# Two-layer modulated trunk with attention, recurrent mixers and an MLP

A Trainium2 kernel in Tile, and a series of changes to it. Each change is traced through the code, then its result is given.

The kernel runs 640 tokens as five tiles of 128 through two layers, each with a mixer, an output projection, a normalisation and an eight-group MLP. The weights other than the modulation's and `gla_w2` arrive in `wraw` tiles, and each is split into a high and a low `F32R` part so that three matmuls per product recover precision. PE runs its instructions in the order in which the code traces them, while an `Order` object runs side chains such as `norm` and `finish` between `gemm` steps, according to a simulated clock. Matmul results go to PSUM tiles of the tags `acc` and `s`; most SBUF intermediates share the 44 slots of tag `g`. Tile derives the semaphores and slot waits from the traced reads and writes.

## The inputs

The reference program's inputs, by name, type and shape:

~~~text
x_prompt: float32 [1, 128, 1024]
x_sample: float32 [1, 512, 1024]
c: float32 [1, 1024]
state_ret: float32 [1, 1, 2, 4, 64, 128]
cache_diff_k: float32 [1, 1, 4, 2, 128, 64]
cache_diff_v: float32 [1, 1, 4, 128, 128]
cache_swa_k: float32 [1, 1, 2, 128, 64]
cache_swa_v: float32 [1, 1, 2, 128, 64]
state_gla: float32 [1, 1, 2, 4, 64, 128]
c_ctx: float32 [1024]
w_mod: float32 [2, 1024, 6144]
b_mod: float32 [2, 6144]
ln_g: float32 [2, 2, 1024]
ln_b: float32 [2, 2, 1024]
w_in_even: float32 [1, 1024, 3072]
w_out_even: float32 [1, 1024, 1024]
ret_decay: float32 [1, 2, 4]
diff_lam: float32 [1, 4, 64]
w_in_odd: float32 [1, 1024, 2336]
w_out_odd: float32 [1, 1024, 1024]
swa_sink: float32 [1, 8]
gla_w2: float32 [1, 2, 16, 256]
gla_b: float32 [1, 2, 256]
w_ff1: float32 [2, 1024, 4096]
w_ff2: float32 [2, 4096, 1024]
~~~

## The kernel

This version passes the check below. Parts that the changes do not touch are left out, as marked.

~~~python
from contextlib import ExitStack
import numpy as np
import concourse.bass as bass
import concourse.tile as tile
from concourse import mybir
from concourse._compat import with_exitstack
F32 = mybir.dt.float32
F32R = mybir.dt.float32r
I32 = mybir.dt.int32
AF = mybir.ActivationFunctionType
ALU = mybir.AluOpType
AX = mybir.AxisListType
PSUM = bass.MemoryType.PSUM
DRAM = bass.MemoryType.DRAM
P = 128
NT = 5
TOK = NT * P
D = 1024
KT = 8
HN = 320
ALPHA = 4.0 ** 0.25
LAM_INIT = 0.2
EPS = 1e-5
QS = 0.125
SLOT = 648
UW = 1024
NEG = -1e30
NSLOT = 44
NRAW = 3
EARLY = (0, 2, 5, 8, 8)
TURN = (0, 2, 1, 3, 4)
NSPL = 5
DEC0, DEC = 0.0, 2.0
MOD_SPACE = (4.0, 3.6)
LO_POOL = 0
DRS = False
UPD = 30.0
WD = 3
WS = 2
MRAW = 3
NSMALL = 4
C_ID = 0
C_RC = C_ID + 128
C_RS = C_RC + 256
C_SW = C_RS + 256
C_KP = C_SW + 256
C_ALL = C_KP + 2
R_DF, R_DB, R_MF, R_MB, R_ALL = 0, 128, 256, 384, 512
V_C = 0
V_CC = 8
V_G = 16
V_B = 48
V_GB = 80
V_BM = 84
V_ALL = V_BM + 96
def _consts():
# ... lines 57 to 84 left out
    for n in range(1, 7):
        L = 64 >> n
        g[:, 64 * n - 64:64 * n] = (j // (2 * L) == q // (2 * L)) & (j // L != q // L)
    return c, r, r2, g
EVEN = ["QK0", "V01", "QK1", "V23", "QK2", "RQK0", "QK3", "RV0", "RQK1", "RV1", "RG0", "RG1"]
ODD = ["SKVG", "GQK0", "GV0", "SQ0", "GQK1", "GV1", "SQ1", "GR0", "GR1"]
OUT_TILES = [[4, 5, 6, 7, 0, 1, 2, 3], [4, 5, 0, 1, 6, 7, 2, 3]]
TABLES = {AF.Exp: 0, AF.Tanh: 0, AF.Sqrt: 1, AF.Ln: 2}
class Op:
    def __init__(self, queue, time, lag, early, deps):
        self.queue, self.time, self.lag, self.early, self.deps, self.end = queue, time, lag, early, deps, None
        self.start, self.after, self.due, self.table = None, [], early, None
# ... lines 97 to 103 left out
class Order:
    def __init__(self, background, follow):
        self.now = 0.0
        self.follow = follow
        self.chains = []
        self.background = background
        self.queues, self.free, self.last = {}, {}, {}
        self.uses = {}
        self.step = []
        self.rings = {}
        self.slots = {}
        self.ring_of, self.first, self.latest = {}, {}, {}
        self.taken = []
        self.fifo = False
        self.table = None
# ... lines 119 to 136 left out
    def meet(x, y):
        return any(a < d and c < b for a, b in x for c, d in y)
    def over(self, op):
        return op.end is not None and op.end <= self.now
    def deps(self, reads, writes):
# ... lines 142 to 151 left out
    def note(self, op, reads, writes):
        for aps, w in ((reads, False), (writes, True)):
            for ap in aps:
                n, p0, p1, runs = self.box(ap)
                self.uses.setdefault(n, []).append((p0, p1, runs, w, op))
    def issue(self, engine, time, reads, writes, lag=0.1):
        op = Op(engine, time, lag, self.now, self.deps(reads, writes))
        op.due = self.now
# ... lines 160 to 176 left out
    def simulate(self, to):
# ... lines 178 to 200 left out
        return True
    def pass_to(self, time):
        self.now = max(self.now, time)
        while self.simulate(self.now):
            pass
    def wait(self, op):
        while op.end is None:
            assert self.simulate(1e30)
        self.pass_to(op.end)
    def product(self, time, reads, out):
        for op in self.deps(reads, [out]):
            if op.deps is not None:
# ... lines 213 to 234 left out
    def reuse(self, ring, size, tile):
        self.ring_of[tile.tensor.name] = ring
        r = self.slots.setdefault(ring, [])
        r.append(tile.tensor.name)
        if len(r) > size:
            old = r.pop(0)
            self.uses[r[-1]] = [(0, P, [(0, 1 << 30)], True, x[4]) for x in self.uses.get(old, ()) if not self.over(x[4])]
    def begin(self):
        self.step = []
    def give(self):
        for x in self.taken:
            x[1] = True
        self.taken = []
    def spawn(self, gen, after=None):
        c = [gen, [], self.now, None]
        if after is None:
            c[1] = self.step[:]
        else:
            c[2] += after
        self.chains.append(c)
# ... lines 255 to 281 left out
    def idle(self):
        self.pass_to(self.now + 0.1)
    def gemm(self, step, cond=None):
        while self.run_ready() or (cond is not None and not cond()):
            if not any(self.ready(c) for c in self.chains) and cond is not None and not cond():
                self.idle()
        self.begin()
        self.background()
        self.begin()
        step()
        self.give()
# ... lines 293 to 297 left out
    def __init__(self, engine, name, order, fixed, rates):
        self.engine, self.name, self.order, self.fixed, self.rates = engine, name, order, fixed, rates
# ... lines 300 to 313 left out
    def __init__(self, order, width):
        self.order, self.width, self.active, self.todo = order, width, 0, []
    def add(self, gens):
        self.todo += gens
        self.fill()
# ... lines 319 to 327 left out
def trunk_kernel(ctx: ExitStack, tc: tile.TileContext, io: dict, layers: int = 2, stop: str = ""):
    nc = tc.nc
    ctx.enter_context(tc.manual_schedule(engines={mybir.EngineType.PE}))
    const = ctx.enter_context(tc.tile_pool(name="const", bufs=1))
    hpool = ctx.enter_context(tc.tile_pool(name="hpool", bufs=4))
    gpool = ctx.enter_context(tc.tile_pool(name="gpool", bufs=NSLOT))
    mtmp = ctx.enter_context(tc.tile_pool(name="mtmp", bufs=1))
    mraw = ctx.enter_context(tc.tile_pool(name="mraw", bufs=MRAW))
    wraw = ctx.enter_context(tc.tile_pool(name="wraw", bufs=NRAW))
    wspl = ctx.enter_context(tc.tile_pool(name="wspl", bufs=NSPL))
    small = ctx.enter_context(tc.tile_pool(name="small", bufs=NSMALL))
    dram = ctx.enter_context(tc.tile_pool(name="dram", bufs=1, space=DRAM))
    ps_acc = ctx.enter_context(tc.tile_pool(name="ps_acc", bufs=4, space=PSUM))
    ps_s = ctx.enter_context(tc.tile_pool(name="ps_s", bufs=2, space=PSUM))
    uid = [0]
    def nm(s):
        uid[0] += 1
        return f"{s}_{uid[0]}"
    def slot(s):
        t = gpool.tile([P, SLOT], F32, tag="g", name=nm(s))
        order.ring_of[t.tensor.name] = "g"
        return t
    def sm(s, shape):
        tag = "s" + "x".join(map(str, shape[1:]))
        t = small.tile(shape, F32, tag=tag, name=nm(s))
        order.reuse(tag, NSMALL, t)
        return t
    def acc(s, keep=False):
        t = ps_acc.tile([P, 512], F32, tag="acc", name=nm(s))
        order.take("acc", 4, t, keep)
        return t
    def pss(s, keep=False):
        t = ps_s.tile([P, 1024], F32, tag="s", name=nm(s))
        order.take("s", 2, t, keep)
        return t
    def load(dst, src):
        n = int(np.prod(dst.shape)) * 4
        op = order.issue("dma", n / 360e3, [src], [dst], 2.0)
        nc.sync.dma_start(dst, src)
        return op
    def follow(op, last):
        if last is not None:
            tc.add_manual_dep(op.ins, last.ins.name, mybir.DependencyInfo(
# ... lines 371 to 375 left out
    def mm(o, a, b, pair=False, **kw):
# ... lines 377 to 383 left out
        order.product(c / 2400.0 + 0.002, [a, b], o)
    def warm(o, n):
        for _ in range(n):
            mm(o, ident, ident, start=True, stop=True)
# ... lines 388 to 392 left out
    def tcol(t):
        return slice(P * t, P * t + P)
    cst = const.tile([P, C_ALL], F32, name="cst")
    vec = const.tile([P, V_ALL], F32, name="vec")
# ... lines 397 to 399 left out
    eps_t = const.tile([P, 1], F32, name="eps_t")
    dve.memset(eps_t, EPS)
    ones = const.tile([P, 128], F32, name="ones")
    cs = const.tile([P, KT, 32], F32, name="cs")
# ... lines 404 to 410 left out
    class Unit:
        def __init__(self, src, kt, n, own=False):
            self.src, self.kt, self.n, self.own = src, kt, n, own
        def load(self):
            tot = self.kt * self.n
            self.raw = wraw.tile([P, UW], F32, tag="wraw", name=nm("wraw"))
            order.reuse("wraw", NRAW, self.raw)
            self.there = load(self.raw[:, :tot], self.src)
        def split(self):
            tot = self.kt * self.n
            raw, self.raw = self.raw, None
            if self.own:
                self.hs, self.ls = [], []
                for k in range(0, self.kt, 2):
                    c = slice(k * self.n, min(k + 2, self.kt) * self.n)
                    w = c.stop - c.start
                    h, l_ = slot("whs")[:, :w].bitcast(F32R), slot("wls")[:, :w].bitcast(F32R)
                    act.copy(h, raw[:, c])
                    vec_tt(l_, raw[:, c], h.bitcast(F32), op=ALU.subtract)
                    self.hs.append(h)
                    self.ls.append(l_)
                self.time = order.step[-1]
                return
            hi = wspl.tile([P, UW], F32R, tag="whi", name=nm("whi"))
            lo = wspl.tile([P, UW], F32R, tag="wlo", name=nm("wlo"))
            order.reuse("whi", NSPL, hi)
            order.reuse("wlo", NSPL, lo)
            act.copy(hi[:, :tot], raw[:, :tot])
            vec_tt(lo[:, :tot], raw[:, :tot], hi[:, :tot].bitcast(F32), op=ALU.subtract)
            self.time = order.step[-1]
            self.hi = hi[:, :tot].rearrange("p (k n) -> p k n", k=self.kt)
            self.lo = lo[:, :tot].rearrange("p (k n) -> p k n", k=self.kt)
    class Piece:
        def __init__(self, units):
            self.units = units
            self.where = [(u, k) for u in units for k in range(u.kt)]
        @staticmethod
        def part(u, tiles, j, s):
            return tiles[j // 2].rearrange("p (k n) -> p k n", n=u.n)[:, j % 2, s]
        def hi(self, k, s=slice(None)):
            u, j = self.where[k]
            return self.part(u, u.hs, j, s) if u.own else u.hi[:, j, s]
        def lo(self, k, s=slice(None)):
            u, j = self.where[k]
            return self.part(u, u.ls, j, s) if u.own else u.lo[:, j, s]
    mods, cols = {}, {}
    class ModChunk:
        def __init__(self, l, c):
            self.l, self.c, self.raw = l, c, {}
        def load(self, k):
            self.raw[k] = mraw.tile([P, 512], F32, tag="mraw", name=nm("wmod"))
            order.reuse("mraw", MRAW, self.raw[k])
            load(self.raw[k], io["w_mod"][self.l, self.c, k])
        def step(self, k):
            raw = self.raw.pop(k)
            if k == KT - 2:
                self.b = slot("brow")
                src = io["b_mod"][self.l, 512 * self.c:512 * self.c + 512].rearrange("(e n) -> e n", e=2)
                for e in range(2):
                    load(self.b[64 * e:64 * e + 64, :256], src[e].partition_broadcast(64))
            if k == 0:
                self.A = [slot("moda"), slot("moda")]
            a0, a1 = (a[:, :512] for a in self.A)
            if k == 0:
                act.activation(a0, raw, AF.Copy, scale=cs[:, k, 0:1])
                pool.tensor_scalar(a1, raw, cs[:, k, 1:2], 0.0, op0=ALU.mult, op1=ALU.add)
            else:
                if self.l == 0:
                    tmp = mtmp.tile([P, 512], F32, tag="modp", name=nm("modp"))
                    order.reuse("modp", 1, tmp)
                    act.activation(tmp, raw, AF.Copy, scale=cs[:, k, 0:1])
                    pool.tensor_tensor(a0, a0, tmp, op=ALU.add)
                else:
                    stt(a0, raw, cs[:, k, 0:1], a0, op0=ALU.mult, op1=ALU.add)
                pool.tensor_scalar(raw, raw, cs[:, k, 1:2], 0.0, op0=ALU.mult, op1=ALU.add)
                pool.tensor_tensor(a1, a1, raw, op=ALU.add)
            if k == KT - 1:
                order.spawn(self.finish())
        def finish(self):
            l, a = self.l, self.c % 2
            kind = self.c // 2
            yield 10.0
            if a == 0:
                mods[l, kind] = dram.tile([2, 2, 512], F32, name=nm("mrow"))
            ps = acc("modps")
            b = self.b
            for j in range(4):
                mm(ps[32 * j:32 * j + 32, :256], ones[:, 0:32], self.A[j % 2][:, 256 * (j // 2):256 * (j // 2) + 256],
                   start=True, stop=True)
            dve.tensor_tensor(b[:, :256], ps[:, :256], b[:, :256], op=ALU.add)
            for r in range(2):
                load(mods[l, kind][r, a, :].rearrange("(e n) -> e n", e=2), b[32 * r:32 * r + 65:64, :256])
            if kind not in (2, 5):
                if a == 0:
                    cols[l, kind] = const.tile([P, 8, 2], F32, name=nm("mcol"))
                for r in range(2):
                    load(cols[l, kind][:, 4 * a:4 * a + 4, r], mods[l, kind][r, a, :].rearrange("(b p) -> p b", p=P))
            done.add(("mod", l, self.c))
            yield 0.0
# ... lines 510 to 512 left out
    rank = {}
    def add_piece(key, us):
        pieces[key] = Piece(us)
        for u in us:
            rank[id(u)] = len(units)
            units.append(u)
# ... lines 519 to 527 left out
    for l in range(layers):
        if l == 1:
            add_piece((1, "SKVG"), [Unit(io["w_odd0"][:, 288 * a:288 * b], b - a, 288)
                                    for a, b in ((0, 3), (3, 6), (6, 8))])
            for n, kname in enumerate(ODD[1:]):
                add_piece((1, kname), [Unit(io["w_odd"][n, u], 4, 256) for u in range(2)])
        for h in range(2):
            for n in range(4):
                add_piece((l, "O", h, n), [Unit(io["w_out"][l, h, n], 4, 256)])
        for g in range(8):
            for n in range(2):
                add_piece((l, "1", 2 * g + n), [Unit(io["w_1"][l, 2 * g + n, u], 4, 256, g + n == 0) for u in range(2)])
            for n in range(2):
                add_piece((l, "2", g, n), [Unit(io["w_2"][l, g, n, u], 2, 512) for u in range(2)])
    pos = [0, 0, 0]
    mod_steps = []
    for l, kinds in ((0, (2, 3, 4, 5)), (1, range(6))):
# ... lines 545 to 548 left out
                    mod_steps += [(chunk, k) for k in range(KT)]
    mod_left = [0.0, 96 if layers > 1 else 0]
    mod_hold = [False]
    split_hold = [False]
    def load_unit():
        units[pos[2]].load()
        pos[2] += 1
    def split_unit():
        if pos[0] == pos[2]:
            load_unit()
        units[pos[0]].split()
        pos[0] += 1
    def mod_step():
        chunk, k = mod_steps.pop(0)
        if k not in chunk.raw:
            chunk.load(k)
        for c, j in mod_steps[:MRAW - 1]:
            if j not in c.raw:
                c.load(j)
        chunk.step(k)
    def background():
        saved = order.step
        held = sum(not u.own for u in units[pos[1]:pos[0]])
        if not split_hold[0] and pos[0] < pos[2] and (units[pos[0]].own or held < NSPL) and order.over(units[pos[0]].there):
            split_unit()
        if pos[2] < min(pos[0] + NRAW, len(units)) and (pos[2] < NRAW or order.over(units[pos[2] - NRAW].time)):
            load_unit()
        for _ in range(2):
            if len(mod_steps) > mod_left[1] and order.now > mod_left[0] and not mod_hold[0]:
                mod_left[0] = max(mod_left[0], order.now - 8.0) + MOD_SPACE[len(mod_steps) <= 96]
                order.begin()
                mod_step()
        order.step = saved
    def need_mods(l, kinds):
        while not all(("mod", l, 2 * c + a) in done for c in kinds for a in range(2)):
            if not order.run_ready():
                if len(mod_steps) > mod_left[1]:
                    order.begin()
                    mod_step()
                order.idle()
# ... lines 589 to 594 left out
    class FT:
        def __init__(self, s):
            self.h = [hpool.tile([P, 4, TOK], F32R, tag="h", name=nm(s + "h")) for _ in range(2)]
            self.l = [hpool.tile([P, 4, TOK], F32R, tag="h", name=nm(s + "l")) for _ in range(2)]
        def hi(self, k, c):
            return self.h[k // 4][:, k % 4, c]
        def lo(self, k, c):
            return self.l[k // 4][:, k % 4, c]
    class Cat:
        def __init__(self):
            self.h, self.l = {}, {}
        def put(self, k, parts):
            self.h[k] = slot("cath")[:, :TOK].bitcast(F32R)
            self.l[k] = slot("catl")[:, :TOK].bitcast(F32R)
            for c, src in parts:
                act.copy(self.h[k][:, c], src)
                vec_tt(self.l[k][:, c], src, self.h[k][:, c].bitcast(F32), op=ALU.subtract)
    def gemm_tok(ps, hi, lo, w, n, ks, t, o=0):
        c = tcol(t)
        for a, k in enumerate(ks):
# ... lines 615 to 618 left out
    def gemm_feat(o, ft, w, f0, c):
        fs = slice(f0, f0 + 128)
        for k in range(KT):
            mm(o, w.hi(k, fs), ft.hi(k, c), start=(k == 0), stop=False)
            mm(o, w.hi(k, fs), ft.lo(k, c), start=False, stop=False)
            mm(o, w.lo(k, fs), ft.hi(k, c), start=False, stop=(k == KT - 1))
    halves = (slice(0, HN), slice(HN, TOK))
    def two(ps2):
        return ps2.rearrange("p (a b) -> p a b", a=2)[:, :, :HN]
    def two2(x):
        return x.rearrange("p (a b) -> p a b", a=2)
    def project(key, ft, post, n=256, cond=None):
        for t in range(NT):
            def step():
                w = use(key)
                ps = acc("proj")
                gemm_tok(ps, ft.hi, ft.lo, w, n, range(KT), t)
                post(t, ps)
            order.gemm(step, cond and (lambda: cond(t)))
    def project_feat(key, ft, post):
        for f in range(2):
            for half in range(2):
                def step():
                    w = use(key)
                    ps = acc("fproj")
                    gemm_feat(ps[:, :HN], ft, w, 128 * f, halves[half])
                    post(f, slice(HN * half, HN * half + HN), ps[:, :HN])
                order.gemm(step)
    def later(f, after=None):
        def gen():
            f()
            yield 0.0
        order.spawn(gen(), after)
    def rsqrt(v, shape, iters=3):
        y = sm("rsq", shape)
        a = sm("rsqa", shape)
        dve.tensor_scalar(y.bitcast(I32), v.bitcast(I32), 1, None, op0=ALU.logical_shift_right)
        dve.tensor_scalar(y.bitcast(I32), y.bitcast(I32), -1.0, float(0x5F3759DF), op0=ALU.mult, op1=ALU.add)
        for _ in range(iters):
            vec_tt(a, y, y, op=ALU.mult)
            stt(a, a, -0.5, v, op0=ALU.mult, op1=ALU.mult)
            stt(y, a, 1.5, y, op0=ALU.add, op1=ALU.mult)
        return y
    X, Y = {}, {}
    def bc_row(dst, src):
        load(dst, src.partition_broadcast(P))
    def gate_rows(l, i):
        rows = []
        for r in range(2):
            rows.append([])
            for a in range(2):
                t = slot("gate")
                bc_row(t[:, :512], mods[l, 2 + 3 * i][r, a, :])
                rows[r].append(t)
        return rows
    def ln_rows(l, i):
        rows = []
        for src in (io["ln_g"], io["ln_b"]):
            rows.append([])
            for a in range(2):
                t = slot("lnrow")
                bc_row(t[:, :512], src[l, i, 512 * a:512 * a + 512])
                rows[-1].append(t)
        return rows
    def norm_cols(l, i):
# ... lines 684 to 687 left out
        A = const.tile([P, 8, 2], F32, name=nm("A"))
        B = const.tile([P, 8, 2], F32, name=nm("B"))
# ... lines 690 to 693 left out
        return A, B
    def gated(t, a, ps, rows, first, c=slice(0, 512)):
        g = rows[1 if t == 0 else 0][a][:, c]
        tmp = slot("tmp")[:, c]
# ... lines 698 to 703 left out
    def rebuild(t, a, rows, op=None):
        x = X[t][a][:, :512]
        pool.tensor_tensor(x, x, rows[0][a][:, :512], op=ALU.mult)
        if op is not None:
            order.step[-1].deps.append(op)
            tc.add_manual_dep(order.step[-1].ins, op.ins.name, mybir.DependencyInfo(
                mybir.DependencyClass.Sync, mybir.DependencyReason.DATA), reason="later")
        pool.tensor_tensor(x, x, rows[1][a][:, :512], op=ALU.add)
    def summed(t, a, ps, g, rows):
        if g == 0:
            if a == 0:
                Y[t] = [slot("y"), slot("y")]
            act.copy(Y[t][a][:, :512], ps)
            return
        y, x = Y[t][a][:, :512], X[t][a][:, :512]
        vec_tt(y, ps, y, op=ALU.add)
        if g == 6:
            pool.tensor_tensor(y, y, rows[1 if t == 0 else 0][a][:, :512], op=ALU.mult)
            stt(x, x, ALPHA, y, op0=ALU.mult, op1=ALU.add)
    def norm(t, rows, ft, A, B, final, key, xd=None):
        cuts = [(0, 0, 512), (1, 0, 512)] if t < NT - 1 else [(0, 0, 256), (0, 256, 512), (1, 0, 256), (1, 256, 512)]
        st = sm("bn", [P, 4, 6])[:, :len(cuts), :]
        mv = sm("mv", [P, 2])
        for i, (a, c0, c1) in enumerate(cuts):
            dve.bn_stats(st[:, i, :], X[t][a][:, c0:c1])
        dve.bn_aggr(mv, st)
        if DRS:
            ve = sm("ve", [P, 1])
            dve.tensor_scalar(ve, mv[:, 1:2], EPS, None, op0=ALU.add)
            r = rsqrt(ve, [P, 1])
        else:
            ve = sm("ve", [P, 1])
            sq = sm("sq", [P, 1])
            act.activation(sq, mv[:, 1:2], AF.Sqrt, bias=eps_t)
            dve.tensor_scalar(ve, mv[:, 1:2], EPS, None, op0=ALU.add)
            r = sm("r", [P, 1])
            q = sm("q", [P, 1])
            dve.reciprocal(r, sq)
            vec_tt(q, r, r, op=ALU.mult)
            stt(q, q, -0.5, ve, op0=ALU.mult, op1=ALU.mult)
            stt(r, q, 1.5, r, op0=ALU.add, op1=ALU.mult)
        nmr = sm("nmr", [P, 1])
        stt(nmr, mv[:, 0:1], -1.0, r, op0=ALU.mult, op1=ALU.mult)
        if not final:
            xn = X[t]
            for a in range(2):
                pool.tensor_scalar(xn[a][:, :512], xn[a][:, :512], r, nmr, op0=ALU.mult, op1=ALU.add)
        time = order.step[:]
        if final:
            cut = (1024, 1024, 1024, 512, 256)[t]
            for a, c0, c1 in ((0, 0, 256), (0, 256, 512), (1, 0, 512)) if t == NT - 1 else ((0, 0, 512), (1, 0, 512)):
                c, far = slice(c0, c1), 512 * a + c1 <= cut
                x, g, b = X[t][a][:, c], rows[0][a][:, c], rows[1][a][:, c]
                if far:
                    act.activation(x, x, AF.Identity, scale=r, bias=nmr)
                    pool.tensor_tensor(x, x, g, op=ALU.mult)
                    pool.tensor_tensor(x, x, b, op=ALU.add)
                else:
                    stt(x, x, mv[:, 0:1], g, op0=ALU.subtract, op1=ALU.mult)
                    stt(x, x, r, b, op0=ALU.mult, op1=ALU.add)
                load(io["y"][t * P:(t + 1) * P, 512 * a + c.start:512 * a + c.stop], x)
            return
        def update():
            for a in range(2):
                rebuild(t, a, rows)
                yield 3.0
            for a in range(2):
                load(xd[a], xn[a][:, :512])
            done.add(("x", *key))
        yield time
        yield "s"
        tp = pss("lnT")
        for k in range(KT):
            transpose(tp[:, tcol(k)], xn[k // 4][:, tcol(k % 4)])
        r_ = 1 if t == 0 else 0
        for a in range(2):
            h = slot("h32")
            for b in range(4):
                k = 4 * a + b
                act.activation(h[:, tcol(b)], tp[:, tcol(k)], AF.Identity,
                                     scale=A[:, k, r_:r_ + 1], bias=B[:, k, r_:r_ + 1])
            h4 = h[:, :512].rearrange("p (b c) -> p b c", b=4)
            hi = ft.h[a][:, :, tcol(t)]
            act.copy(hi, h4)
            (pool if a < LO_POOL and t < NT - 1 else dve).tensor_tensor(ft.l[a][:, :, tcol(t)], h4, hi.bitcast(F32), op=ALU.subtract)
        if xd is not None:
            order.spawn(update(), UPD)
        yield
        done.add(key)
    first_mod = const.tile([P, 2, 8, 2], F32, name="first_mod")
    sc1 = const.tile([P, 8, 2], F32, name="sc1")
# ... lines 795 to 814 left out
    def mod_cols(h, row):
        tp = acc("modT")
        for e in range(2):
            transpose(tp[:, tcol(e)], row[:, tcol(e)])
        for s in range(2):
            o = V_BM + 8 * s + 4 * h
            vec_tt(first_mod[:, s, 4 * h:4 * h + 4, :].rearrange("p (b e) r -> p e b r", e=2),
                   tp[:, :256].rearrange("p (e s b r) -> p e s b r", e=2, s=2, b=2)[:, :, s, :, 0:2],
                   vec[:, o:o + 4].rearrange("p (b e) -> p e b", e=2).unsqueeze(3).broadcast_to([P, 2, 2, 2]), op=ALU.add)
        dve.tensor_scalar(sc1[:, 4 * h:4 * h + 4, :], first_mod[:, 1, 4 * h:4 * h + 4, :], 1.0, None, op0=ALU.add)
    def modulated(h, xt, t):
        r_ = 1 if t == 0 else 0
        h32 = slot("h32")
        for b in range(4):
            k = 4 * h + b
            scale, bias = sc1[:, k, r_:r_ + 1], first_mod[:, 0, k, r_:r_ + 1]
            if b % 2:
                pool.tensor_scalar(h32[:, tcol(b)], xt[b][:, tcol(t)], scale, bias, op0=ALU.mult, op1=ALU.add)
            else:
                act.activation(h32[:, tcol(b)], xt[b][:, tcol(t)], AF.Identity, scale=scale, bias=bias)
        h4 = h32[:, :512].rearrange("p (b c) -> p b c", b=4)
        hi = ft.h[h][:, :, tcol(t)]
        dve.tensor_copy(hi, h4)
        vec_tt(ft.l[h][:, :, tcol(t)], h4, hi.bitcast(F32), op=ALU.subtract)
    early = [pss("early", True), pss("early", True), acc("early", True)]
    def early_bank(t):
        return early[t // 2][:, 512 * (t % 2):512 * (t % 2) + 512]
    def early_part(t, h):
        for n in range(2):
            w, o, c = pieces[0, EVEN[n]], early_bank(t)[:, 256 * n:256 * n + 256], tcol(t)
            for k in range(4 * h, 4 * h + 4):
                mm(o, ft.hi(k, c), w.hi(k), start=(k == 0 and n == 0), stop=False)
                mm(o, ft.hi(k, c), w.lo(k), start=False, stop=False)
                mm(o, ft.lo(k, c), w.hi(k), start=False, stop=(k == KT - 1 and n == 1))
    ls = const.tile([P, 2], F32, name="ls")
    nlam = const.tile([P, 1], F32, name="nlam")
    sk = const.tile([P, 8], F32, name="sink")
    ns = const.tile([P, 8], F32, name="nsink")
# ... lines 853 to 883 left out
    load(cst[:, C_RC:], io["consts"][:, C_RC:])
    mod_cols(0, row)
    order.give()
    warm(early_bank(0)[:, :128], 14)
    modulated(0, xt, 0)
    split_unit()
    for t in range(1, NT):
# ... lines 891 to 893 left out
    lam(dls)
    ps = acc("mod0")
    for k in range(KT):
        for t in range(NT):
# ... lines 898 to 903 left out
    order.give()
    early_part(4, 0)
    load_unit()
    for t in TURN:
        modulated(1, xt1, t)
    start.close()
    order.give()
    order.fifo = False
    mod_left[0] = order.now
    def rope(ps, t, maps):
        w = maps * 64
        C = cst[:, C_RC + 64 * (t - 1):C_RC + 64 * t].unsqueeze(1).broadcast_to([P, maps, 64])
        S = cst[:, C_RS + 64 * (t - 1):C_RS + 64 * t].rearrange("p (r h f) -> p r h f", r=2, h=2)
        a = slot("ropea")
        vec_tt(a[:, :w].rearrange("p (m d) -> p m d", m=maps), ps.rearrange("p (m d) -> p m d", m=maps), C, op=ALU.mult)
        b = a[:, w:2 * w].rearrange("p (m r h f) -> p m r h f", m=maps, r=2, h=2)
        v = ps.rearrange("p (m r h f) -> p m r h f", m=maps, r=2, h=2)
        for h in range(2):
            vec_tt(b[:, :, :, h, :], v[:, :, :, 1 - h, :],
                   S[:, :, h, :].unsqueeze(1).broadcast_to([P, maps, 2, 16]), op=ALU.mult)
        return a
    def transposed(s, src, n=NT):
        parts = []
        for c0, c1 in ((0, min(4, n)), (4, n)):
            if c1 > c0:
                tp = acc(s)
                for i in range(c0, c1):
                    transpose(tp[:, tcol(i - c0)], src[:, tcol(i)])
                parts.append((slice(128 * c0, 128 * c1), tp[:, :128 * (c1 - c0)]))
        return parts
    def head_norm(o_list, gate_list, mulc, rs0=None):
        n = len(o_list) * NT
        mv = sm("hmv", [P, n, 2])
        for a, o in enumerate(o_list):
            for t in range(NT):
                st = sm("hbn", [P, 6])
                dve.bn_stats(st, o[:, tcol(t)])
                dve.bn_aggr(mv[:, a * NT + t, :], st)
        ve = sm("hve", [P, n])
        if rs0 is not None:
            s2 = sm("hs2", [P, n])
            vec_tt(s2, rs0, rs0, op=ALU.mult)
            vec_tt(ve, mv[:, :, 1], s2, op=ALU.mult)
            dve.tensor_scalar(ve, ve, EPS, None, op0=ALU.add)
        else:
            dve.tensor_scalar(ve, mv[:, :, 1], EPS, None, op0=ALU.add)
        r = rsqrt(ve, [P, n])
        if rs0 is not None:
            vec_tt(r, r, rs0, op=ALU.mult)
        if mulc != 1.0:
            dve.tensor_scalar(r, r, mulc, None, op0=ALU.mult)
        nmr = sm("nmr", [P, n])
        stt(nmr, mv[:, :, 0], -1.0, r, op0=ALU.mult, op1=ALU.mult)
        for a, o in enumerate(o_list):
            for t in range(NT):
                j = a * NT + t
                act.activation(o[:, tcol(t)], o[:, tcol(t)], AF.Identity, scale=r[:, j:j + 1], bias=nmr[:, j:j + 1])
            if gate_list is not None:
                pool.tensor_tensor(o[:, :TOK], o[:, :TOK], gate_list[a][:, :TOK], op=ALU.mult)
    def gate_project(key, ft, L):
        def post(t, ps):
# ... lines 965 to 971 left out
        def ready():
            L.gated = True
        later(ready)
    def value_post(vs, out=None):
        def post(t, ps):
            if not vs:
                vs.extend([slot("v"), slot("v")])
            for b in range(2):
                act.copy(vs[b][:, tcol(t)], ps[:, tcol(b)])
                if out is not None and t == 0:
                    load(out[b], vs[b][:, 0:128])
        return post
    def value_project(key, ft, vs, out=None):
        project(key, ft, value_post(vs, out))
    class Linear:
        def __init__(self, q, s_in, s_out):
            self.q, self.s_in, self.s_out = q, s_in, s_out
            self.vs, self.gated, self.free, self.done = [], False, False, False
        def start(self):
            q = self.q
            S = self.S = [slot("Sf"), slot("Sb")]
# ... lines 993 to 1040 left out
    def v3(e):
        return e[:, :TOK].rearrange("p (t c) -> p t c", t=NT)
    def bc3(e):
        return e.unsqueeze(1).broadcast_to([P, NT, 128])
    def even_mixer(ft, cat, out_half):
        dec = const.tile([P, 2, 2], F32, name="dec")
        QW = slot("QW")
        KW = const.tile([P, 2, 4], F32, name="KW")
        DM = slot("DM")
        rd = const.tile([P, 8], F32, name="rd")
        bc_row(rd, io["ret_decay"])
        def decays():
# ... lines 1053 to 1059 left out
            lgc = const.tile([P, 2, 2], F32, name="lgc")
# ... lines 1061 to 1071 left out
            DB = slot("DB")
# ... lines 1073 to 1082 left out
        R = [Linear(q, io["state_ret"], io["o_ret"]) for q in range(2)]
        def rqk(q):
            L = R[q]
            L.qk = [slot("rqT"), slot("rkT")]
            def post(f, c, ps):
                act.copy(L.qk[f][:, c], ps)
            project_feat((0, f"RQK{q}"), ft, post)
        def ret_chain(q):
            yield lambda: "decays" in done
            L = R[q]
# ... lines 1093 to 1117 left out
        V = {}
        H = [dict(left=NT) for _ in range(4)]
        def qk_post(h):
# ... lines 1121 to 1137 left out
            def turns():
                st["Q"], st["K"], st["KL"] = [], [], []
                yield
                for i in (2, 3, 0, 1):
# ... lines 1142 to 1146 left out
                    X_ = slot("qkh")[:, :TOK].bitcast(F32R)
# ... lines 1148 to 1151 left out
                    else:
                        KL = slot("qkl")[:, :TOK].bitcast(F32R)
# ... lines 1154 to 1166 left out
        def qk(h):
            project((0, f"QK{h}"), ft, qk_post(h))
        def value_args(h):
            V[h] = []
            return V[h], [io["o_dv"][h], io["o_dv"][h + 1]]
        def values(h):
            value_project((0, f"V{h}{h + 1}"), ft, *value_args(h))
        units_d = Group(order, WD)
        def diff_unit(h, t):
            st = H[h]
            if "o" not in st:
                st["o"] = slot("od")
                st["sums"] = const.tile([P, NT, 2], F32, name=nm("sums"))
# ... lines 1180 to 1228 left out
        def diff_tail(h):
            st = H[h]
            rs0 = sm("rs0", [P, NT])
            dve.reciprocal(rs0, st["sums"][:, :, 0])
            head_norm([st["o"]], None, 1.0 - LAM_INIT, rs0)
            yield
            cat.put(4 + h, transposed("catT", st["o"]))
            yield
            st["done"] = True
        def diff(h):
            def gen():
                yield lambda: "ready" in H[h]
                units_d.add([diff_unit(h, t) for t in (1, 2, 3, 4, 0)])
            order.spawn(gen())
        posts = [qk_post(0), value_post(*value_args(0))]
        for t in TURN:
            split_hold[0] = t in TURN[:2]
            def step():
                pos[1] = 2
                early_part(t, 1)
                for n in range(2):
                    posts[n](t, early_bank(t)[:, 256 * n:256 * n + 256])
                if t % 2 or t == NT - 1:
                    order.release(early[t // 2])
            order.gemm(step)
        del early[:]
        order.spawn(decays(), DEC0)
        later(lambda: diff(0), 2.0)
        qk(1)
# ... lines 1258 to 1273 left out
    def odd_mixer(ft, cat, out_half):
# ... lines 1275 to 1285 left out
        def skv_post(t, ps):
            kk = slot("kk")
            k4 = kk[:, :256].rearrange("p (m u d) -> p m u d", m=2, u=2)
            if t == 0:
                for u in range(2):
                    act.copy(k4[:, :, u, :], ps[:, :128].rearrange("p (m d) -> p m d", m=2))
                for m in range(2):
                    load(io["o_sk"][m], k4[:, m, 0, :])
            else:
                a = rope(ps[:, :128], t, 2)
                x, y = (a[:, c:c + 128].rearrange("p (m d) -> p m d", m=2).unsqueeze(2).broadcast_to([P, 2, 2, 64])
                        for c in (0, 128))
                vec_tt(k4, x, y, op=ALU.add)
            act.copy(sv[:, tcol(t)], ps[:, 128:256])
            act.copy(kk[:, 256:288], ps[:, 256:288])
            if t == 0:
                for m in range(2):
                    load(io["o_sv"][m], sv[:, 64 * m:64 * m + 64])
            def turn():
                tp = acc("skT")
                for m in range(2):
                    transpose(tp[:, tcol(m)], kk[:, tcol(m)])
# ... lines 1308 to 1312 left out
        G = [Linear(q, io["state_gla"], io["o_gla"]) for q in range(2)]
        def gqk(q):
            L = G[q]
# ... lines 1316 to 1319 left out
        def gates(q):
            L = G[q]
# ... lines 1322 to 1339 left out
            for d in range(2):
                ev = es[d][:, :TOK]
                vec_tt(ev, ms[d][:, :TOK], ev, op=ALU.subtract)
                A = slot("gA")
# ... lines 1344 to 1348 left out
        def gla_chain(q):
            L = G[q]
# ... lines 1351 to 1400 left out
            def ends():
# ... lines 1402 to 1404 left out
                L.dc = const.tile([P, 2, NT], F32, name=nm("gdc"))
# ... lines 1406 to 1429 left out
            for n in range(7):
                yield L.ready
                E = L.E
# ... lines 1433 to 1451 left out
        W = [dict(left=NT) for _ in range(2)]
        def sq(m):
            st = W[m]
            st["q"] = [slot("sqT"), slot("sqT")]
# ... lines 1456 to 1564 left out
        def swa(m):
            units_s.add([swa_unit(m, t) for t in range(NT)])
# ... lines 1567 to 1591 left out
    def out_projection(l, cat, env, h, t, a):
        ks = OUT_TILES[l][4 * h:4 * h + 4]
        cut = h == 1 and t == NT - 1 and a == 1
        for n in range(2):
            if n == 0 or cut:
                ps = acc("ops")
            w = use((l, "O", h, 2 * a + n), (l, "O", h, 2 * a if h == 0 or t == NT - 1 else 0))
            gemm_tok(ps, lambda k, c: cat.h[k][:, c], lambda k, c: cat.l[k][:, c], w, 256, ks, t, 256 * n)
            if cut:
                c = slice(256 * n, 256 * n + 256)
                gated(t, a, ps[:, c], env["rows"], False, c)
        if not cut:
            gated(t, a, ps, env["rows"], h == 0)
    def squared(src, hi, lo, r):
        act.activation(r, src, AF.Relu)
        act.activation(hi, r, AF.Square)
        vec_tt(r, r, r, op=ALU.mult)
        vec_tt(lo, r, hi.bitcast(F32), op=ALU.subtract)
    def layer(l, ft, xd):
# ... lines 1611 to 1614 left out
        def out_half(h, cond):
            order.drain(cond)
            need_mods(l, (2,))
            env["rows"] = gate_rows(l, 0)
            for a in range(2):
                for t in range(NT):
                    def step():
                        if a == 0:
                            X[t] = [None, None]
                        X[t][a] = slot("x")
                        src = io["x"][t * P:(t + 1) * P, 512 * a:512 * a + 512] if l == 0 else xd[t][a]
                        load(X[t][a][:, :512], src)
                        out_projection(l, cat, env, 0, t, a)
                    order.gemm(step, None if l == 0 else lambda: ("x", "h", l - 1, t) in done)
        cond = (even_mixer if l == 0 else odd_mixer)(ft, cat, out_half)
        ln = ln_rows(l, 0)
        need_mods(l, (3, 4))
        mod_hold[0] = True
        A, B = norm_cols(l, 0)
        ft = FT("h")
        for t in range(NT):
            for a in range(2):
                order.gemm(lambda: out_projection(l, cat, env, 1, t, a), cond)
            order.spawn(norm(t, ln, ft, A, B, False, ("m", l, t)))
        del cat, env
        rows = None
        for g in range(8):
            last = g == 7
            parts = [(slot("ghi")[:, :TOK].bitcast(F32R), slot("glo")[:, :TOK].bitcast(F32R)) for _ in range(4)]
            if g == 0:
                mod_hold[0] = False
                for c, last_t in ((slice(0, 256), 1), (slice(256, TOK), NT - 1)):
                    for f in range(4):
                        def step():
                            w = use((l, "1", f // 2), (l, "1", 0))
                            o = acc("ff1")[:, :c.stop - c.start]
                            gemm_feat(o, ft, w, 128 * (f % 2), c)
                            squared(o, parts[f][0][:, c], parts[f][1][:, c], slot("relu2")[:, c])
                        order.gemm(step, lambda: all(("m", l, t) in done for t in range(last_t + 1)))
                mod_left[1] = 0
            else:
                if g == 6:
                    need_mods(l, (5,))
                    rows = gate_rows(l, 1)
                for f in range(4):
                    sp = pss("ff") if f < 2 else None
                    for half in range(2):
                        c = halves[half]
                        def step():
                            o = sp[:, 512 * half:512 * half + HN] if f < 2 else acc("ff")[:, :HN]
                            gemm_feat(o, ft, use((l, "1", 2 * g + f // 2)), 128 * (f % 2), c)
                            if f >= 2:
                                squared(o, parts[f][0][:, c], parts[f][1][:, c], slot("relu2")[:, c])
                        order.gemm(step)
                    if f < 2:
                        squared(two(sp), *[two2(x) for x in (*parts[f], slot("relu2")[:, :TOK])])
# ... lines 1671 to 1690 left out
            else:
                ln = ln_rows(l, 1)
                ft_n = A = B = None
                if not last_layer:
                    need_mods(l + 1, (0, 1))
                    mod_hold[0] = True
                    A, B = norm_cols(l, 1)
                    ft_n = FT("h")
                xd = [[dram.tile([P, 512], F32, name=nm("xd")) for _ in range(2)] for _ in range(NT)]
# ... lines 1700 to 1712 left out
_OUTS = [("y", (640, 1024)), ("o_ret", (2, 4, 64, 128)), ("o_dk", (4, 2, 128, 64)), ("o_dv", (4, 128, 128)),
# ... lines 1714 to 1720 left out
def _units(w):
    return np.moveaxis(w.reshape(*w.shape[:-1], 2, UW), -2, -3)
# ... lines 1723 to 1784 left out
def kernel(**inputs):
# ... lines 1786 to 1792 left out
    for name, a in arrays.items():
        io[name] = nc.dram_tensor(f"in_{name}", a.shape, _mybir.dt.from_np(a.dtype), kind="ExternalInput").ap()
    for name, shape in _OUTS:
        io[name] = nc.dram_tensor(f"out_{name}", shape, F32, kind="ExternalOutput").ap()
# ... lines 1797 to 1804 left out
~~~

## The check

Each version is built for the chip and then run in the instruction-level simulator with its race detector on. The run must end, and the outputs must be finite and agree with the reference within bounds. A version can fail by a data race (a PSUM bank conflict among them), a semaphore race, a deadlock, NaN or inf, wrong values, a read of memory that it has not written, or a refusal by the build. The simulator fills memory that was never written with NaN and refuses most reads of bytes that still belong to an earlier tile. Tile gives a tile its slot at its first write; tiles of one tag take their slots in the order in which the code first writes them, while other ready work may be reordered; a deadlock over slots is found when the kernel is built.

## Change 1, to the kernel above

~~~diff
--- before.py
+++ after.py
@@ -444,15 +444,12 @@
         def __init__(self, units):
             self.units = units
             self.where = [(u, k) for u in units for k in range(u.kt)]
-        @staticmethod
-        def part(u, tiles, j, s):
-            return tiles[j // 2].rearrange("p (k n) -> p k n", n=u.n)[:, j % 2, s]
         def hi(self, k, s=slice(None)):
             u, j = self.where[k]
-            return self.part(u, u.hs, j, s) if u.own else u.hi[:, j, s]
+            return u.hi[:, j, s]
         def lo(self, k, s=slice(None)):
             u, j = self.where[k]
-            return self.part(u, u.ls, j, s) if u.own else u.lo[:, j, s]
+            return u.lo[:, j, s]
     mods, cols = {}, {}
     class ModChunk:
         def __init__(self, l, c):
@@ -489,7 +486,6 @@
         def finish(self):
             l, a = self.l, self.c % 2
             kind = self.c // 2
-            yield 10.0
             if a == 0:
                 mods[l, kind] = dram.tile([2, 2, 512], F32, name=nm("mrow"))
             ps = acc("modps")
@@ -536,7 +532,7 @@
                 add_piece((l, "O", h, n), [Unit(io["w_out"][l, h, n], 4, 256)])
         for g in range(8):
             for n in range(2):
-                add_piece((l, "1", 2 * g + n), [Unit(io["w_1"][l, 2 * g + n, u], 4, 256, g + n == 0) for u in range(2)])
+                add_piece((l, "1", 2 * g + n), [Unit(io["w_1"][l, 2 * g + n, u], 4, 256) for u in range(2)])
             for n in range(2):
                 add_piece((l, "2", g, n), [Unit(io["w_2"][l, g, n, u], 2, 512) for u in range(2)])
     pos = [0, 0, 0]
~~~

The change sends the two units of each layer's first `w_1` piece through the shared `whi` and `wlo` tiles instead of their own slots, and drops the `yield 10.0` that opens `finish`. Two things are to be checked: whether the four units that both passes of `g == 0` read stay resident within `NSPL` buffers, and whether the matmuls of `finish` take their place on PE without a wait cycle over `modps`.

A `w_1` unit has 4 × 256 = 1,024 columns, exactly `UW`, and pieces 0 and 1 of `g == 0` hold two units each, so four `whi`/`wlo` pairs are needed. `split_unit` walks `units` in order. The four `(l, "O", 1, n)` units stand just before them: the first `w_1` unit takes the fifth buffer, and the next three wait for output-projection matmuls that PE runs before any `ff1` matmul. Both passes over `c` read only these four units. The first `w_2` unit takes the fifth buffer, and the one after it waits for the second pass, which does not need it. With `own` unset, `split` sets `hi` and `lo`.

`step` spawns `finish` after its last add into `self.A`, and `b` is loaded at `k == KT - 2`, so all operands are traced before the four matmuls. PE is the first writer of `modps`, so that tile's turn in tag `acc` is PE's own order. Its only reader, `dve.tensor_tensor` into `b`, needs no later PE work, so the slot comes back. `yield 10.0` neither read nor wrote anything, and `yield 0.0` keeps `finish` a generator.

Verdict: it passes the check.

Result: the version passed the check.

## Change 2, to the kernel above

~~~diff
--- before.py
+++ after.py
@@ -884,7 +884,6 @@
     load(cst[:, C_RC:], io["consts"][:, C_RC:])
     mod_cols(0, row)
     order.give()
-    warm(early_bank(0)[:, :128], 14)
     modulated(0, xt, 0)
     split_unit()
     for t in range(1, NT):
@@ -904,7 +903,7 @@
     order.give()
     early_part(4, 0)
     load_unit()
-    for t in TURN:
+    for t in range(NT):
         modulated(1, xt1, t)
     start.close()
     order.give()
@@ -1241,8 +1240,7 @@
                 units_d.add([diff_unit(h, t) for t in (1, 2, 3, 4, 0)])
             order.spawn(gen())
         posts = [qk_post(0), value_post(*value_args(0))]
-        for t in TURN:
-            split_hold[0] = t in TURN[:2]
+        for t in range(NT):
             def step():
                 pos[1] = 2
                 early_part(t, 1)
@@ -1293,9 +1291,9 @@
                     load(io["o_sk"][m], k4[:, m, 0, :])
             else:
                 a = rope(ps[:, :128], t, 2)
-                x, y = (a[:, c:c + 128].rearrange("p (m d) -> p m d", m=2).unsqueeze(2).broadcast_to([P, 2, 2, 64])
-                        for c in (0, 128))
-                vec_tt(k4, x, y, op=ALU.add)
+                for u in range(2):
+                    pool.tensor_tensor(k4[:, :, u, :], a[:, :128].rearrange("p (m d) -> p m d", m=2),
+                                            a[:, 128:256].rearrange("p (m d) -> p m d", m=2), op=ALU.add)
             act.copy(sv[:, tcol(t)], ps[:, 128:256])
             act.copy(kk[:, 256:288], ps[:, 256:288])
             if t == 0:
~~~

The change drops the `warm` matmuls, walks the early token tiles in `range(NT)` order without setting `split_hold`, and forms `k4` with two `pool` additions. Two things are to be checked: whether each tile of `early` is released only after every bank in it has been read, and whether the two additions read only SBUF and fill both `u` halves of `k4` before `kk` is transposed.

`early_bank(t)` maps t = 0, 1 to `early[0]`, t = 2, 3 to `early[1]` and t = 4 to `early[2]`. Each step runs `early_part(t, 1)` and both `posts` before testing `if t % 2 or t == NT - 1`. In `range(NT)` order the releases come at t = 1, 3 and 4, each after every bank in its tile was handed to its readers. `warm` only wrote `early_bank(0)[:, :128]`. The first matmul of `early_part(0, 0)` has `start` set, and the Trainium skill's page on PSUM says such a matmul clears the written-bits of the whole bank and overwrites, so nothing depended on those columns. `split_hold` stays at its initial `False`, and splitting is still bounded by `held < NSPL`.

`rope` with `maps` = 2 fills columns 0:128 and 128:256 of the `slot("ropea")` tile. Both additions read those columns and write `kk`, another `slot` tile, so GpSimd touches SBUF alone. Each covers `[P, 2, 64]`, and u = 0 and 1 together fill all 256 columns. `turn` transposes `kk[:, tcol(m)]`, a traced read of those columns, so Tile orders it after both writes.

Verdict: it passes the check.

Result: the version passed the check.

## Change 3, on top of change 2

~~~diff
--- before.py
+++ after.py
@@ -444,15 +444,12 @@
         def __init__(self, units):
             self.units = units
             self.where = [(u, k) for u in units for k in range(u.kt)]
-        @staticmethod
-        def part(u, tiles, j, s):
-            return tiles[j // 2].rearrange("p (k n) -> p k n", n=u.n)[:, j % 2, s]
         def hi(self, k, s=slice(None)):
             u, j = self.where[k]
-            return self.part(u, u.hs, j, s) if u.own else u.hi[:, j, s]
+            return u.hi[:, j, s]
         def lo(self, k, s=slice(None)):
             u, j = self.where[k]
-            return self.part(u, u.ls, j, s) if u.own else u.lo[:, j, s]
+            return u.lo[:, j, s]
     mods, cols = {}, {}
     class ModChunk:
         def __init__(self, l, c):
@@ -489,7 +486,6 @@
         def finish(self):
             l, a = self.l, self.c % 2
             kind = self.c // 2
-            yield 10.0
             if a == 0:
                 mods[l, kind] = dram.tile([2, 2, 512], F32, name=nm("mrow"))
             ps = acc("modps")
@@ -536,7 +532,7 @@
                 add_piece((l, "O", h, n), [Unit(io["w_out"][l, h, n], 4, 256)])
         for g in range(8):
             for n in range(2):
-                add_piece((l, "1", 2 * g + n), [Unit(io["w_1"][l, 2 * g + n, u], 4, 256, g + n == 0) for u in range(2)])
+                add_piece((l, "1", 2 * g + n), [Unit(io["w_1"][l, 2 * g + n, u], 4, 256) for u in range(2)])
             for n in range(2):
                 add_piece((l, "2", g, n), [Unit(io["w_2"][l, g, n, u], 2, 512) for u in range(2)])
     pos = [0, 0, 0]
@@ -549,7 +545,6 @@
                     mod_steps += [(chunk, k) for k in range(KT)]
     mod_left = [0.0, 96 if layers > 1 else 0]
     mod_hold = [False]
-    split_hold = [False]
     def load_unit():
         units[pos[2]].load()
         pos[2] += 1
@@ -568,8 +563,7 @@
         chunk.step(k)
     def background():
         saved = order.step
-        held = sum(not u.own for u in units[pos[1]:pos[0]])
-        if not split_hold[0] and pos[0] < pos[2] and (units[pos[0]].own or held < NSPL) and order.over(units[pos[0]].there):
+        if pos[0] < min(pos[1] + NSPL, pos[2]) and order.over(units[pos[0]].there):
             split_unit()
         if pos[2] < min(pos[0] + NRAW, len(units)) and (pos[2] < NRAW or order.over(units[pos[2] - NRAW].time)):
             load_unit()
@@ -765,11 +759,15 @@
             return
         def update():
             for a in range(2):
-                rebuild(t, a, rows)
-                yield 3.0
-            for a in range(2):
-                load(xd[a], xn[a][:, :512])
+                x = X[t][a][:, :512]
+                pool.tensor_tensor(x, xn[a][:, :512], rows[0][a][:, :512], op=ALU.mult)
+                pool.tensor_tensor(x, x, rows[1][a][:, :512], op=ALU.add)
             done.add(("x", *key))
+            yield
+            if xd is not None:
+                for a in range(2):
+                    load(xd[a], X[t][a][:, :512])
+        order.spawn(update(), UPD)
         yield time
         yield "s"
         tp = pss("lnT")
@@ -786,8 +784,6 @@
             hi = ft.h[a][:, :, tcol(t)]
             act.copy(hi, h4)
             (pool if a < LO_POOL and t < NT - 1 else dve).tensor_tensor(ft.l[a][:, :, tcol(t)], h4, hi.bitcast(F32), op=ALU.subtract)
-        if xd is not None:
-            order.spawn(update(), UPD)
         yield
         done.add(key)
     first_mod = const.tile([P, 2, 8, 2], F32, name="first_mod")
@@ -1623,7 +1619,7 @@
                         src = io["x"][t * P:(t + 1) * P, 512 * a:512 * a + 512] if l == 0 else xd[t][a]
                         load(X[t][a][:, :512], src)
                         out_projection(l, cat, env, 0, t, a)
-                    order.gemm(step, None if l == 0 else lambda: ("x", "h", l - 1, t) in done)
+                    order.gemm(step)
         cond = (even_mixer if l == 0 else odd_mixer)(ft, cat, out_half)
         ln = ln_rows(l, 0)
         need_mods(l, (3, 4))
@@ -1649,11 +1645,10 @@
                             gemm_feat(o, ft, w, 128 * (f % 2), c)
                             squared(o, parts[f][0][:, c], parts[f][1][:, c], slot("relu2")[:, c])
                         order.gemm(step, lambda: all(("m", l, t) in done for t in range(last_t + 1)))
+                need_mods(l, (5,))
                 mod_left[1] = 0
+                rows = gate_rows(l, 1)
             else:
-                if g == 6:
-                    need_mods(l, (5,))
-                    rows = gate_rows(l, 1)
                 for f in range(4):
                     sp = pss("ff") if f < 2 else None
                     for half in range(2):
~~~

The change drops own-slot weights, `split_hold` and the `finish` delay, spawns `update` early in every non-final `norm`, removes the `done` condition on `out_half`'s gemm, and fetches `gate_rows` during group 0. Two things are to be checked: whether `rows` is applied to each `X[t]` exactly once, after `norm`'s transposes of `xn`, and whether each `xd` tile is written before `out_half` loads it.

The middle norms are spawned as `norm(t, ln, ft, A, B, False, ("m", l, t))`, with `xd` left `None`. In the version it starts from, `update` was spawned only under `if xd is not None`, so it never ran for them, and `norm` left `X[t]` scaled by `r` and `nmr` alone. That version is correct, and the residual in `stt(x, x, ALPHA, y, op0=ALU.mult, op1=ALU.add)` needs `ln_g` and `ln_b`. They therefore reach the middle `X[t]` outside `update`, in code that the diff leaves alone.

Now `order.spawn(update(), UPD)` has no condition, so `rows` is applied to all five middle tiles a second time. The error starts in layer 0's MLP residual and passes through `xd` and layer 1's `ft` into `o_sk`, `o_sv`, `o_gla` and `y`. Layer 0's mixer outputs precede it.

The spawn also stands before the transposes of `xn`, which are the same tiles, with only a delay between. `xd` is still written by `update`, but the gemm steps of `out_half` no longer wait until `update` has run. Those are further risks; the double application occurs in layer 0 whatever the delays are.

Verdict: it gives wrong values.

Result: the version gave wrong values.

~~~text
output 0 (1, 128, 1024): relative error 3.924e-02 (under 2e-2 is asked for); farthest at (0, 95, 147): 3.3540561199188232 for 3.1034960746765137
output 1 (1, 512, 1024): relative error 4.791e-02 (under 2e-2 is asked for); farthest at (0, 368, 877): 3.1534903049468994 for 2.688593626022339
output 2 (1, 1, 2, 4, 64, 128): relative error 2.375e-06 (under 2e-2 is asked for); farthest at (0, 0, 0, 0, 1, 106): 4.585400581359863 for 4.585361480712891
output 3 (1, 1, 4, 2, 128, 64): relative error 4.428e-07 (under 2e-2 is asked for); farthest at (0, 0, 3, 1, 74, 58): -2.2206101417541504 for -2.220613956451416
output 4 (1, 1, 4, 128, 128): relative error 4.426e-07 (under 2e-2 is asked for); farthest at (0, 0, 0, 59, 59): 1.1656147241592407 for 1.1656179428100586
[cut]
~~~
